# A change to a kernel

A Trainium2 kernel in Tile. Each change is traced through the code before it is run; then its result is given, and at the end why.

## The inputs

From the reference program:

~~~python
D_MODEL = 2048
BATCH = 1
SEQ = 512
DEPTH = 1
ATTN_WIDTH = D_MODEL // 2
HEAD_DIM_ATTN = 128
N_HEADS_ATTN = ATTN_WIDTH // HEAD_DIM_ATTN
DILATION_PATTERNS = ((128, 1), (512, 4), (2048, 16))
RET_WIDTH = D_MODEL // 2
N_HEADS_RET = 4
RET_V_DIM = RET_WIDTH // N_HEADS_RET
RET_QK_DIM = RET_V_DIM // 2
RET_CHUNK = 128
MIX_WIDTH = ATTN_WIDTH + RET_WIDTH
IN_SPLIT_SIZES = (ATTN_WIDTH, ATTN_WIDTH, ATTN_WIDTH, ATTN_WIDTH,
                  N_HEADS_RET * RET_QK_DIM, N_HEADS_RET * RET_QK_DIM, RET_WIDTH, RET_WIDTH)
IN_PROJ_WIDTH = sum(IN_SPLIT_SIZES)
IN_SPLIT_IDX = tuple(int(i) for i in np.cumsum(IN_SPLIT_SIZES)[:-1])
NORM_EPS = 1e-6
MASK_VALUE = -1e30
kernel_name = "hybrid_dilated_attn_retention_encoder"
_drawn_inputs = setup_inputs
def setup_inputs(seed: int = 0) -> dict:
    key = jax.random.key(seed)
    ks = jax.random.split(key, 10)
    f32 = jnp.float32
    x = jax.random.normal(ks[0], (BATCH, SEQ, D_MODEL), f32)
    c = jax.random.normal(ks[1], (BATCH, D_MODEL), f32)
    norm_gain = 1.0 + 0.02 * jax.random.normal(ks[2], (DEPTH, D_MODEL), f32)
    w_ada = 0.5 * D_MODEL ** -0.5 * jax.random.normal(ks[3], (DEPTH, D_MODEL, 3 * D_MODEL), f32)
    b_ada = 0.02 * jax.random.normal(ks[4], (DEPTH, 3 * D_MODEL), f32)
    w_in = D_MODEL ** -0.5 * jax.random.normal(ks[5], (DEPTH, D_MODEL, IN_PROJ_WIDTH), f32)
    w_out = MIX_WIDTH ** -0.5 * jax.random.normal(ks[6], (DEPTH, MIX_WIDTH, D_MODEL), f32)
    gamma = 1.0 - jnp.exp2(-5.0 - jnp.arange(N_HEADS_RET, dtype=f32))
    base_logit = jnp.log(gamma) - jnp.log1p(-gamma)
    ret_decay_logit_f = base_logit[None] + 0.1 * jax.random.normal(ks[7], (DEPTH, N_HEADS_RET), f32)
    ret_decay_logit_b = base_logit[None] + 0.1 * jax.random.normal(ks[8], (DEPTH, N_HEADS_RET), f32)
    final_gain = 1.0 + 0.02 * jax.random.normal(ks[9], (D_MODEL,), f32)
    return {"x": x, "c": c, "norm_gain": norm_gain, "w_ada": w_ada, "b_ada": b_ada,
            "w_in": w_in, "w_out": w_out, "ret_decay_logit_f": ret_decay_logit_f,
            "ret_decay_logit_b": ret_decay_logit_b, "final_gain": final_gain}
def setup_inputs(seed=0):
    import zlib
    import numpy as np
    out = dict(_drawn_inputs(seed))
    spreads = {}
    factors = {'norm_gain': 8.0, 'b_ada': 3.662, 'final_gain': 2.789}
    for name, (base, spread) in spreads.items():
        noise = np.random.default_rng([zlib.crc32(name.encode()), seed]).standard_normal(out[name].shape)
        drawn = base * np.exp(spread * noise) if base else spread * noise
        out[name] = __import__('jax').numpy.asarray(drawn.astype(out[name].dtype))
    for name, factor in factors.items():
        out[name] = (out[name] * factor).astype(out[name].dtype)
    return out
~~~

## The kernel

This version passes the check below.

~~~python
import math
from contextlib import ExitStack
import concourse.bass as bass
import concourse.tile as tile
from concourse import mybir
from concourse.masks import make_identity
from concourse._compat import with_exitstack
F32 = mybir.dt.float32
F32R = mybir.dt.float32r
I32 = mybir.dt.int32
AF = mybir.ActivationFunctionType
ALU = mybir.AluOpType
AX = mybir.AxisListType
PSUM = bass.MemoryType.PSUM
P = 128
D = 2048
S = 512
NT = S // P
NK = D // P
HD = 128
N_HEADS_A = 8
N_HEADS_R = 4
RET_V = 256
EPS = 1e-6
SLOPES = [2.0 ** (-8.0 * (h + 1.0) / N_HEADS_A) for h in range(N_HEADS_A)]
SCALE = HD ** -0.5
MASK = -1e30
TW = 2 * S - P
OFF = S - P
OFF_QA, OFF_KA, OFF_VA, OFF_ZA = 0, 1024, 2048, 3072
OFF_QR, OFF_KR, OFF_VR, OFF_ZR = 4096, 4608, 5120, 6144
UC = 256
CHUNKS = [1, 2, 2, 3, 4, 4]
N_PERSIST = 2
RAW, WB, LOOK, EB, YB = 3, 3, 2, 1, 20
@with_exitstack
def trunk_kernel(ctx, tc, x, c, norm_gain, w_ada, b_ada, w_in, w_out, dec_f, dec_b, final_gain, out):
    nc = tc.nc
    x2, o2 = x[0], out[0]
    wi, wo, wa = w_in[0], w_out[0], w_ada[0]
    const = ctx.enter_context(tc.tile_pool(name="const", bufs=1))
    wp = ctx.enter_context(tc.tile_pool(name="wp", bufs=2))
    psP = ctx.enter_context(tc.tile_pool(name="psP", bufs=4, space=PSUM))
    ps_scope = ExitStack()
    psA = ps_scope.enter_context(tc.tile_pool(name="psA", bufs=3, space=PSUM))
    psM = ps_scope.enter_context(tc.tile_pool(name="psM", bufs=1, space=PSUM))
    small = ctx.enter_context(tc.tile_pool(name="small", bufs=8))
    def bank(pool, nm):
        return pool.tile([P, 512], F32, tag="b", name=nm)
    def f32(ap):
        return ap.bitcast(F32)
    def raw_tile():
        return wp.tile([P, 1024], F32, tag="raw", name="raw", bufs=RAW)
    def rsqrt_mean(dst, ss, inv_n, n):
        ms = small.tile([P, 4], F32, tag="ms", name="ms")
        nc.vector.tensor_scalar(ms[:, :n], ss, inv_n, EPS, op0=ALU.mult, op1=ALU.add)
        nc.gpsimd.tensor_tensor(dst, ms[:, :n], mhalf[:, :n], op=ALU.pow)
    def mm3(o, lh, ll, rh, rl, start, stop):
        nc.tensor.matmul(o, lh, rh, start=start, stop=False, skip_group_check=True)
        nc.tensor.matmul(o, lh, rl, start=False, stop=False, skip_group_check=True)
        nc.tensor.matmul(o, ll, rh, start=False, stop=stop, skip_group_check=True)
    c_row = const.tile([NK, P], F32, name="c_row")
    nc.sync.dma_start(c_row, c.rearrange("b (k p) -> (b k) p", p=P))
    hp_scope = ExitStack()
    hp = hp_scope.enter_context(tc.tile_pool(name="hp", bufs=1, side="right"))
    hh = [hp.tile([P, S], F32R, name=f"hh{k}") for k in range(NK)]
    hl = [hp.tile([P, S], F32R, name=f"hl{k}") for k in range(NK)]
    xn_scope = ExitStack()
    xp = xn_scope.enter_context(tc.tile_pool(name="xp", bufs=1, side="right"))
    aap = xn_scope.enter_context(tc.tile_pool(name="aap", bufs=2, side="right"))
    ident = const.tile([P, P], F32, name="ident")
    make_identity(nc, ident)
    ones = const.tile([P, P], F32, name="ones")
    nc.gpsimd.memset(ones, 1.0)
    mhalf = const.tile([P, 4], F32, name="mhalf")
    nc.gpsimd.memset(mhalf, -0.5)
    mln2 = const.tile([P, 1], F32, name="mln2")
    nc.gpsimd.memset(mln2, -math.log(2.0))
    ps0 = bank(psM, "ps0")
    nc.tensor.transpose(ps0[:, 0:NK], c_row, ident[0:NK, 0:NK])
    ct = const.tile([P, NK], F32, name="ct")
    ce = const.tile([P, NK], F32, name="ce")
    nc.scalar.activation(ce, ps0[:, 0:NK], AF.Exp, scale=-1.0)
    nc.vector.tensor_scalar_add(ce, ce, 1.0)
    nc.vector.reciprocal(ce, ce)
    nc.vector.tensor_tensor(ct, ps0[:, 0:NK], ce, op=ALU.mult)
    av = const.tile([P, NK], F32, name="av")
    sv = const.tile([P, NK], F32, name="sv")
    md = const.tile([P, 2 * NK], F32, name="md")
    def ada_pieces(k0, nk):
        n = nk * P
        acc = aap.tile([P, 2, 4 * P], F32, tag="aacc", name="aacc")
        npc = max(1, 1024 // (2 * n))
        def piece(kr, npc):
            raw = aap.tile([P, 1024], F32, tag="araw", name="araw", bufs=4)
            rv = raw[:, : npc * 2 * n].rearrange("p (a b f) -> p a b f", a=npc, b=2)
            src = wa[kr * P : (kr + npc) * P, 0 : 2 * D].rearrange(
                "(a p) (b f) -> p a b f", p=P, b=2
            )[:, :, :, k0 * P : k0 * P + n]
            if npc == 1:
                nc.sync.dma_start(rv[:, 0], src[:, 0])
            else:
                for b in range(2):
                    nc.sync.dma_start(rv[:, :, b], src[:, :, b])
            for a in range(npc):
                if kr + a == 0:
                    nc.vector.tensor_scalar_mul(acc[:, :, :n], rv[:, a], ct[:, 0:1])
                else:
                    nc.vector.scalar_tensor_tensor(
                        acc[:, :, :n], rv[:, a], ct[:, kr + a : kr + a + 1], acc[:, :, :n],
                        op0=ALU.mult, op1=ALU.add,
                    )
        def sums():
            ks = slice(k0, k0 + nk)
            for b in range(2):
                ps = bank(psM, "psm")
                for j in range(nk):
                    nc.tensor.transpose(ps[:, j * P : (j + 1) * P], acc[:, b, j * P : (j + 1) * P], ident)
                for j in range(nk):
                    junk = aap.tile([P, P], F32, tag="junk", name="junk")
                    col = b * NK + k0 + j
                    nc.scalar.activation(
                        junk, ps[:, j * P : (j + 1) * P], AF.Identity, accum_out=md[:, col : col + 1]
                    )
            nc.vector.tensor_tensor(sv[:, ks], md[:, ks], bg[:, ks], op=ALU.add)
            sl = slice(NK + k0, NK + k0 + nk)
            nc.vector.tensor_tensor(av[:, ks], md[:, sl], bg[:, sl], op=ALU.add)
            nc.vector.tensor_tensor(av[:, ks], av[:, ks], bg[:, 32 + k0 : 32 + k0 + nk], op=ALU.mult)
        def make_h(k):
            ps = bank(psM, "psx")
            for t in range(NT):
                nc.tensor.transpose(ps[:, t * P : (t + 1) * P], xn[t][:, k * P : (k + 1) * P], ident)
            tmp = aap.tile([P, S], F32, tag="ht", name="ht")
            for dst in (hh[k], tmp):
                nc.scalar.activation(
                    dst, ps, AF.Identity, scale=av[:, k : k + 1], bias=sv[:, k : k + 1]
                )
            nc.vector.tensor_tensor(hl[k], tmp, f32(hh[k]), op=ALU.subtract)
        return (
            [(lambda kr=kr: piece(kr, npc)) for kr in range(0, NK, npc)]
            + [sums]
            + [(lambda k=k: make_h(k)) for k in range(k0, k0 + nk)]
        )
    nxt = ada_pieces(0, CHUNKS[0])
    for f in nxt[: -1 - CHUNKS[0]]:
        f()
    bg_row = const.tile([48, P], F32, name="bg_row")
    nc.sync.dma_start(bg_row[0:32, :], b_ada[:, 0 : 2 * D].rearrange("b (k p) -> (b k) p", p=P))
    nc.sync.dma_start(bg_row[32:48, :], norm_gain.rearrange("b (k p) -> (b k) p", p=P))
    dec = const.tile([P, 8], F32, name="dec")
    nc.tensor.transpose(ps0[:, 64:112], bg_row, ident[0:48, 0:48])
    bg = const.tile([P, 48], F32, name="bg")
    nc.vector.tensor_copy(bg, ps0[:, 64:112])
    nc.vector.tensor_scalar_add(bg[:, 16:32], bg[:, 16:32], 1.0)
    ssx = const.tile([P, NT, 2], F32, name="ssx")
    rsx = const.tile([P, NT], F32, name="rsx")
    xn = []
    cuts = [(0, 1024, D)] * (NT - 1) + [(0, 1536, D)]
    for t in range(NT):
        xt = xp.tile([P, D], F32, name=f"xt{t}")
        for a, b in zip(cuts[t], cuts[t][1:]):
            nc.sync.dma_start(xt[:, a:b], x2[t * P : (t + 1) * P, a:b])
        xn.append(xt)
    for t in range(NT):
        for h, (a, b) in enumerate(zip(cuts[t], cuts[t][1:])):
            sq = aap.tile([P, 1536], F32, tag="sq", name="sq", bufs=1)
            nc.scalar.activation(sq[:, : b - a], xn[t][:, a:b], AF.Square, accum_out=ssx[:, t, h : h + 1])
        ms = small.tile([P, 2], F32, tag="ms2", name="ms2", bufs=2)
        nc.vector.tensor_scalar(ms[:, 0:1], ssx[:, t, 0:1], 1.0 / D, EPS, op0=ALU.mult, op1=ALU.add)
        nc.vector.scalar_tensor_tensor(
            ms[:, 1:2], ssx[:, t, 1:2], 1.0 / D, ms[:, 0:1], op0=ALU.mult, op1=ALU.add
        )
        nc.gpsimd.tensor_tensor(rsx[:, t : t + 1], ms[:, 1:2], mhalf[:, 0:1], op=ALU.pow)
        for a, b in ((0, 256), (256, 1024), (1024, D)) if t == NT - 1 else ((0, D),):
            nc.vector.tensor_scalar_mul(xn[t][:, a:b], xn[t][:, a:b], rsx[:, t : t + 1])
    for f in nxt[-1 - CHUNKS[0] :]:
        f()
    dec = const.tile([P, 8], F32, name="dec")
    nc.sync.dma_start(dec[:, 0:4], dec_f[0:1, :].to_broadcast([P, 4]))
    nc.sync.dma_start(dec[:, 4:8], dec_b[0:1, :].to_broadcast([P, 4]))
    dlt = const.tile([P, TW], F32, name="dlt")
    lcn = const.tile([P, TW], F32, name="lcn")
    lg = const.tile([P, 8], F32, name="lg")
    nlg = const.tile([P, 8], F32, name="nlg")
    def table_pieces(scratch):
        V = nc.vector
        t2 = scratch[:, 0:TW]
        tf = scratch[:, TW : 2 * TW]
        ti = tf.bitcast(I32)
        def p0():
            nc.gpsimd.iota(ti, pattern=[[1, TW]], base=-OFF, channel_multiplier=-1)
            V.tensor_copy(dlt, ti)
            nc.scalar.activation(lcn, dlt, AF.Abs)
        def p1():
            V.tensor_single_scalar(t2, lcn, 256.0, op=ALU.is_le)
            V.tensor_single_scalar(lcn, lcn, 64.0, op=ALU.is_le)
        def p2():
            V.tensor_single_scalar(ti, ti, 15, op=ALU.bitwise_and)
            V.scalar_tensor_tensor(lcn, ti, 0.0, lcn, op0=ALU.is_equal, op1=ALU.add)
        def p3():
            V.tensor_single_scalar(ti, ti, 3, op=ALU.bitwise_and)
            V.scalar_tensor_tensor(t2, ti, 0.0, t2, op0=ALU.is_equal, op1=ALU.mult)
        def p4():
            V.tensor_tensor(lcn, lcn, t2, op=ALU.add)
            V.tensor_scalar(t2, lcn, 2.0, math.log(2.0), op0=ALU.is_equal, op1=ALU.mult)
        def p5():
            V.tensor_scalar(tf, lcn, 3.0, math.log(3.0), op0=ALU.is_equal, op1=ALU.mult)
            V.tensor_tensor(t2, t2, tf, op=ALU.add)
        def p6():
            V.tensor_scalar(tf, lcn, 0.0, MASK, op0=ALU.is_equal, op1=ALU.mult)
            V.tensor_tensor(lcn, t2, tf, op=ALU.add)
        def p7():
            e8 = small.tile([P, 8], F32, tag="e8", name="e8", bufs=1)
            z8 = small.tile([P, 8], F32, tag="z8", name="z8", bufs=1)
            q8 = small.tile([P, 8], F32, tag="q8", name="q8", bufs=1)
            nc.scalar.activation(e8, dec, AF.Abs)
            nc.scalar.activation(e8, e8, AF.Exp, scale=-1.0)
            V.tensor_scalar_add(z8, e8, 2.0)
            V.reciprocal(z8, z8)
            V.tensor_tensor(z8, z8, e8, op=ALU.mult)
            V.tensor_tensor(q8, z8, z8, op=ALU.mult)
            V.memset(lg, 1.0 / 19.0)
            for n in range(17, 0, -2):
                V.tensor_tensor(lg, lg, q8, op=ALU.mult)
                V.tensor_scalar_add(lg, lg, 1.0 / n)
            V.tensor_tensor(lg, lg, z8, op=ALU.mult)
            V.tensor_single_scalar(e8, dec, 0.0, op=ALU.min)
            V.scalar_tensor_tensor(lg, lg, -2.0, e8, op0=ALU.mult, op1=ALU.add)
            V.tensor_scalar_mul(nlg, lg, -1.0)
        return [p0, p1, p2, p3, p4, p5, p6, p7]
    yp = ctx.enter_context(tc.tile_pool(name="yp", bufs=YB))
    ytiles = [None] * NK
    def y_new(k):
        ytiles[k] = yp.tile([P, S], F32, tag="y", name=f"y{k}")
        return ytiles[k]
    queue = []
    pending = []
    def conv(src, n):
        hi = wp.tile([P, 512], F32R, tag="whi", name="whi", bufs=WB)
        lo = wp.tile([P, 512], F32R, tag="wlo", name="wlo", bufs=WB)
        dh, dl = hi[:, :n], lo[:, :n]
        if len(src.shape) == 3:
            dh = dh.rearrange("p (k f) -> p k f", k=src.shape[1])
            dl = dl.rearrange("p (k f) -> p k f", k=src.shape[1])
        nc.scalar.copy(dh, src)
        nc.vector.tensor_tensor(dl, src, f32(dh), op=ALU.subtract)
        return hi, lo
    def shared_conv(c0s, k0, nk):
        m = len(c0s)
        lo_c = min(c0s)
        st = {}
        def cv(j):
            if "raw" not in st:
                raw = raw_tile()
                rv = raw[:, : nk * m * UC].rearrange("p (k f) -> p k f", k=nk)
                nc.sync.dma_start(
                    rv,
                    wi[k0 * P : (k0 + nk) * P, lo_c : lo_c + m * UC].rearrange("(k p) f -> p k f", p=P),
                )
                st["raw"] = rv
            off = (c0s[j] - lo_c) // UC
            if nk == 1:
                if off // 2 not in st:
                    a, b = off // 2 * 512, min(off // 2 * 512 + 512, m * UC)
                    st[off // 2] = conv(st["raw"][:, 0, a:b], b - a)
                w = st[off // 2]
                o = off % 2 * UC
                return w[0][:, o : o + UC], w[1][:, o : o + UC]
            return conv(st["raw"][:, :, off * UC : (off + 1) * UC], nk * UC)
        return [(lambda j=j: cv(j)) for j in range(m)]
    def run_queue():
        while queue:
            f = queue.pop(0)
            if f is None:
                return
            f()
    def feed(item):
        pending.append((item, item["conv"]()))
        if len(pending) > LOOK:
            flush_one()
    def flush_one():
        item, wt = pending.pop(0)
        item["mm"](wt)
        run_queue()
    def flush():
        while pending:
            flush_one()
    def unit_items(mode, c0, k0, nk, pss, start, stop, post, cvf=None):
        items = []
        hold = {}
        ks = list(range(k0, k0 + nk))
        for a in range(0, nk, 2):
            kk = ks[a : a + 2]
            def cv(a=a, kk=kk):
                if a % 4 == 0:
                    m = min(4, nk - a)
                    raw = raw_tile()
                    nc.sync.dma_start(
                        raw[:, : m * UC].rearrange("p (k f) -> p k f", k=m),
                        wi[(k0 + a) * P : (k0 + a + m) * P, c0 : c0 + UC].rearrange(
                            "(k p) f -> p k f", p=P
                        ),
                    )
                    hold["raw"] = raw
                return conv(hold["raw"][:, (a % 4) * UC : (a % 4 + len(kk)) * UC], len(kk) * UC)
            def mm(wt, kk=kk, last=(a + 2 >= nk)):
                if "ps" not in hold:
                    hold["ps"] = pss()
                ps = hold["ps"]
                wh = wt[0].rearrange("p (k f) -> p k f", f=UC)
                wl = wt[1].rearrange("p (k f) -> p k f", f=UC)
                if mode == "T":
                    for ft in range(2):
                        fs = slice(ft * P, (ft + 1) * P)
                        for j, k in enumerate(kk):
                            mm3(
                                ps[ft], wh[:, j, fs], wl[:, j, fs], hh[k], hl[k],
                                start and k == k0, stop and k == k0 + nk - 1,
                            )
                else:
                    for t in range(NT):
                        o = ps[t // 2][:, (t % 2) * UC : (t % 2 + 1) * UC]
                        ts = slice(t * P, (t + 1) * P)
                        for j, k in enumerate(kk):
                            mm3(
                                o, hh[k][:, ts], hl[k][:, ts], wh[:, j, :], wl[:, j, :],
                                start and k == k0 and t % 2 == 0, stop and k == k0 + nk - 1,
                            )
                if last:
                    post(ps)
            items.append({"conv": cvf or cv, "mm": mm})
        return items
    pools = {}
    cur = {}
    def split(hi, lo, src, scale=1.0):
        nc.scalar.activation(hi, src, AF.Copy, scale=scale)
        if scale == 1.0:
            nc.vector.tensor_tensor(lo, src, f32(hi), op=ALU.subtract)
        else:
            nc.vector.scalar_tensor_tensor(lo, src, scale, f32(hi), op0=ALU.mult, op1=ALU.subtract)
    def ev_split(key, scale, g):
        def ev(srcs):
            for i in range(2):
                h = pools["w"].tile([P, 512], F32R, tag=f"{key}h{i}", name=f"{key}h{i}", bufs=1)
                l = pools["w"].tile([P, 512], F32R, tag=f"{key}l{i}", name=f"{key}l{i}", bufs=1)
                split(h, l, srcs[i], scale)
                cur[f"{key}h{i}", g], cur[f"{key}l{i}", g] = h, l
        return ev
    def ev_v(g):
        def ev(srcs):
            h = pools["w"].tile([P, NT, UC], F32R, tag="vh", name="vh", bufs=2)
            l = pools["w"].tile([P, NT, UC], F32R, tag="vl", name="vl", bufs=2)
            for i in range(2):
                split(
                    h[:, 2 * i : 2 * i + 2, :].rearrange("p t f -> p (t f)"),
                    l[:, 2 * i : 2 * i + 2, :].rearrange("p t f -> p (t f)"),
                    srcs[i],
                )
            cur["vh", g], cur["vl", g] = h, l
        return ev
    def ev_z(g):
        def ev(srcs):
            for i in range(2):
                s = pools["w"].tile([P, 512], F32, tag=f"g{i}", name=f"g{i}", bufs=2)
                e = pools["w"].tile([P, 512], F32, tag="e", name="e", bufs=EB)
                nc.scalar.activation(s, srcs[i], AF.Exp, bias=mln2)
                nc.scalar.activation(e, srcs[i], AF.Abs)
                nc.scalar.activation(e, e, AF.Tanh, scale=0.5)
                nc.vector.scalar_tensor_tensor(s, s, 0.5, srcs[i], op0=ALU.min, op1=ALU.mult)
                nc.vector.scalar_tensor_tensor(s, e, 1.0, s, op0=ALU.add, op1=ALU.mult)
                cur[f"g{i}", g] = s
        return ev
    def pair_units(g):
        return {
            "q": ("T", OFF_QA + g * UC, ev_split("q", SCALE, g)),
            "k": ("T", OFF_KA + g * UC, ev_split("k", 1.0, g)),
            "v": ("N", OFF_VA + g * UC, ev_v(g)),
            "z": ("T", OFF_ZA + g * UC, ev_z(g)),
        }
    def attention(hd, i2):
        st = {}
        def begin():
            for n in ("qh", "ql", "kh", "kl", "g"):
                st[n] = cur[f"{n}{i2}", hd // 2]
            st["vh"], st["vl"] = cur["vh", hd // 2], cur["vl", hd // 2]
            wk = pools["w"]
            ad = wk.tile([P, TW], F32, tag="tab", name="ad", bufs=1)
            nc.scalar.activation(ad, dlt, AF.Abs, scale=SLOPES[hd])
            nc.vector.tensor_tensor(ad, lcn, ad, op=ALU.subtract)
            st["ad"] = ad
            st["pth"] = wk.tile([P, NT, S], F32R, tag="pth", name="pth", bufs=1)
            st["ptl"] = wk.tile([P, NT, S], F32R, tag="ptl", name="ptl", bufs=1)
        def scores(tiles):
            wk = pools["w"]
            pts = []
            for i in tiles:
                qs = slice(i * P, (i + 1) * P)
                sp = bank(psA, "sp")
                mm3(sp, st["qh"][:, qs], st["ql"][:, qs], st["kh"], st["kl"], True, True)
                pt = wk.tile([P, S], F32, tag="p", name="pt", bufs=2)
                nm = small.tile([P, 1], F32, tag="nm", name="nm")
                den = small.tile([P, 1], F32, tag="den", name="den")
                nc.vector.tensor_tensor_reduce(
                    pt, sp, st["ad"][:, OFF - P * i : OFF - P * i + S], -1.0, 3.0e38, ALU.add, ALU.min, nm
                )
                nc.scalar.activation(pt, pt, AF.Exp, scale=-1.0, bias=nm, accum_out=den)
                pts.append((pt, den))
            for pt, den in pts:
                nc.vector.reciprocal(den, den)
                nc.vector.tensor_scalar_mul(pt, pt, den)
            st["p"] = list(zip(tiles, pts))
        def trans():
            for i, (pt, den) in st["p"]:
                qs = slice(i * P, (i + 1) * P)
                tp_ = bank(psA, "tp")
                for j in range(NT):
                    nc.tensor.transpose(tp_[:, j * P : (j + 1) * P], pt[:, j * P : (j + 1) * P], ident)
                tv = tp_.rearrange("p (j t) -> p j t", j=NT)
                nc.scalar.copy(st["pth"][:, :, qs], tv)
                nc.vector.tensor_tensor(
                    st["ptl"][:, :, qs], tv, f32(st["pth"][:, :, qs]), op=ALU.subtract
                )
        def pv():
            op = bank(psA, "op")
            es = slice(i2 * P, (i2 + 1) * P)
            for j in range(NT):
                mm3(
                    op, st["vh"][:, j, es], st["vl"][:, j, es],
                    st["pth"][:, j, :], st["ptl"][:, j, :], j == 0, j == NT - 1,
                )
            nc.vector.tensor_tensor(y_new(hd), op, st["g"], op=ALU.mult)
        return [
            begin, lambda: scores((0, 1)), None, None, trans, lambda: scores((2, 3)), None, None,
            trans, None, None, pv, None,
        ]
    def retention(r, i2, part="all"):
        st = {}
        def begin():
            for n in ("qh", "ql", "kh", "kl"):
                st[n] = cur[f"{n}{i2}", 10 + r // 2]
            st["vh"], st["vl"] = cur["vh", 20 + r], cur["vl", 20 + r]
            wk = pools["w"]
            dt = wk.tile([P, TW], F32, tag="tab", name="dt", bufs=1)
            nc.vector.tensor_scalar_mul(dt, dlt, lg[:, r : r + 1])
            nc.vector.scalar_tensor_tensor(
                dt, dlt, nlg[:, 4 + r : 5 + r], dt, op0=ALU.mult, op1=ALU.min
            )
            nc.scalar.activation(dt, dt, AF.Exp)
            nc.vector.scalar_tensor_tensor(dt, dlt, 0.0, dt, op0=ALU.is_equal, op1=ALU.add)
            st["dt"] = dt
            st["pth"] = wk.tile([P, NT, S], F32R, tag="pth", name="pth", bufs=1)
            st["ptl"] = wk.tile([P, NT, S], F32R, tag="ptl", name="ptl", bufs=1)
            st["ss"] = small.tile([P, 4], F32, tag="ss", name="ss")
            st["ops"] = []
        def scores(tiles):
            wk = pools["w"]
            for j in tiles:
                js = slice(j * P, (j + 1) * P)
                sp = bank(psA, "sp")
                mm3(sp, st["kh"][:, js], st["kl"][:, js], st["qh"], st["ql"], True, True)
                pt = wk.tile([P, S], F32, tag="p", name="pt", bufs=2)
                nc.vector.tensor_tensor(pt, sp, st["dt"][:, OFF - P * j : OFF - P * j + S], op=ALU.mult)
                nc.scalar.copy(st["pth"][:, j, :], pt)
                nc.vector.tensor_tensor(st["ptl"][:, j, :], pt, f32(st["pth"][:, j, :]), op=ALU.subtract)
        def pv(b):
            op = bank(psA, "op")
            st["ops"].append(op)
            for i in (2 * b, 2 * b + 1):
                o = op[:, (i % 2) * RET_V : (i % 2 + 1) * RET_V]
                ts = slice(i * P, (i + 1) * P)
                for j in range(NT):
                    mm3(
                        o, st["pth"][:, j, ts], st["ptl"][:, j, ts], st["vh"][:, j, :], st["vl"][:, j, :],
                        j == 0 and i % 2 == 0, j == NT - 1,
                    )
                sc = pools["w"].tile([P, RET_V], F32, tag="yn", name="sc", bufs=2)
                nc.scalar.activation(sc, o, AF.Square, accum_out=st["ss"][:, i : i + 1])
            if b == 1:
                st["rs"] = small.tile([P, 4], F32, tag="rs", name="rs")
                rsqrt_mean(st["rs"], st["ss"], 1.0 / RET_V, 4)
        def fin():
            tps = [bank(psA, "tp") for _ in range(2)]
            for i in range(NT):
                o = st["ops"][i // 2][:, (i % 2) * RET_V : (i % 2 + 1) * RET_V]
                gsrc = cur[f"g{i // 2}", 20 + r][:, (i % 2) * RET_V : (i % 2 + 1) * RET_V]
                yn = pools["w"].tile([P, RET_V], F32, tag="yn", name="yn", bufs=2)
                nc.vector.scalar_tensor_tensor(
                    yn, o, st["rs"][:, i : i + 1], gsrc, op0=ALU.mult, op1=ALU.mult
                )
                for f in range(2):
                    nc.tensor.transpose(
                        tps[f][:, i * P : (i + 1) * P], yn[:, f * P : (f + 1) * P], ident
                    )
            for f in range(2):
                y = y_new(8 + 2 * r + f)
                if f:
                    nc.scalar.copy(y, tps[f])
                else:
                    nc.vector.tensor_copy(y, tps[f])
        first = [
            begin, lambda: scores((0, 1)), None, lambda: scores((2, 3)), None, None,
            lambda: pv(0), None, lambda: pv(1), None,
        ]
        return first, [fin, None]
    pu = [pair_units(g) for g in range(4)]
    ph1 = [pu[0][n] for n in "qkvz"] + [pu[1][n] for n in "qkvz"] + [pu[2][n] for n in "qkvz"]
    NU = len(ph1)
    persist = [[bank(psP, "pp") for _ in range(2)] for u in range(N_PERSIST)]
    accs = {}
    begun = set()
    keep_now = {}
    GROUPS = [[0], [1], [2, 6, 10], [3, 7, 11], [4, 8], [5, 9]]
    ORDER = [u for g in GROUPS for u in g]
    for u in range(N_PERSIST, NU):
        accs[u] = [yp.tile([P, 512], F32, tag="y", name=f"acc{u}_{i}") for i in range(2)]
    k0 = 0
    for ci, nk in enumerate(CHUNKS):
        lastc = ci == len(CHUNKS) - 1
        nxt = []
        if not lastc:
            n2 = CHUNKS[ci + 1]
            parts = [min(4, n2 - i) for i in range(0, n2, 4)]
            for i, p in enumerate(parts):
                nxt += ada_pieces(k0 + nk + sum(parts[:i]), p)
        if lastc:
            xn_scope.close()
            wk_scope = ExitStack()
            pools["w"] = wk_scope.enter_context(tc.tile_pool(name="wk", bufs=1))
            nxt = table_pieces(pools["w"].tile([P, NT * S], F32, tag="pth", name="tabs", bufs=1))
        items = []
        order = ORDER
        if (len(CHUNKS) - 1 - ci) % 2:
            order = order[::-1]
        if lastc:
            order = list(range(NU))
        cvs = {}
        if nk <= 2:
            for g in GROUPS:
                per = 4 // nk
                for i in range(0, len(g), per):
                    part = g[i : i + per]
                    for u, f in zip(part, shared_conv([ph1[u][1] for u in part], k0, nk)):
                        cvs[u] = f
        loose = [u for u in order if u >= N_PERSIST]
        kept, keep_now = keep_now, {} if lastc else {loose[-1]: None}
        for u in order:
            mode, c0, ev = ph1[u]
            def post(ps, u=u, ev=ev):
                if u in keep_now:
                    keep_now[u] = ps
                    return
                if u >= N_PERSIST:
                    for i in range(2):
                        if u not in begun:
                            nc.scalar.copy(accs[u][i], ps[i])
                        else:
                            nc.vector.tensor_tensor(accs[u][i], accs[u][i], ps[i], op=ALU.add)
                    begun.add(u)
                if lastc:
                    src = accs[u] if u >= N_PERSIST else ps
                    if u < 4:
                        ev(src)
                    else:
                        queue.append(lambda: ev(src))
                    if u % 4 == 3:
                        for i in range(2):
                            queue.extend(attention(2 * (u // 4) + i, i))
            if u < N_PERSIST:
                pss = lambda u=u: persist[u]
                start, stop = ci == 0, lastc
            elif u in kept:
                pss = lambda u=u, kept=kept: kept[u]
                start, stop = False, u not in keep_now
            else:
                pss = lambda: [bank(psA, "pw") for _ in range(2)]
                start, stop = True, u not in keep_now
            items += unit_items(mode, c0, k0, nk, pss, start, stop, post, cvs.get(u))
        done = 0
        for n, it in enumerate(items):
            feed(it)
            upto = min(len(nxt), n + 1 if lastc else (len(nxt) * (n + 1) + len(items) - 1) // len(items))
            for f in nxt[done:upto]:
                f()
            done = upto
        flush()
        k0 += nk
    ps_scope.close()
    psA = ctx.enter_context(tc.tile_pool(name="psB", bufs=4, space=PSUM))
    held = []
    def whole(mode, c0, post):
        def pss():
            while len(held) > 1:
                f = queue.pop(0)
                if f is not None:
                    f()
            held.append(c0)
            return [bank(psP, "pp") for _ in range(2)]
        for it in unit_items(mode, c0, 0, NK, pss, True, True, post):
            feed(it)
    def run_unit(unit, after=()):
        mode, c0, ev = unit
        def post(ps):
            def evac():
                ev(ps)
                held.pop(0)
            queue.append(evac)
            queue.extend(after)
        whole(mode, c0, post)
    def heads(g):
        return attention(2 * g, 0) + attention(2 * g + 1, 1)
    run_unit(pu[3]["v"])
    run_unit(pu[3]["z"])
    run_unit(pu[3]["q"])
    run_unit(pu[3]["k"], heads(3))
    rq = [("T", OFF_QR + i * UC, ev_split("q", 1.0, 10 + i)) for i in range(2)]
    rk = [("T", OFF_KR + i * UC, ev_split("k", SCALE, 10 + i)) for i in range(2)]
    rv = [("N", OFF_VR + i * UC, ev_v(20 + i)) for i in range(4)]
    rz = [("N", OFF_ZR + i * UC, ev_z(20 + i)) for i in range(4)]
    ra = [retention(r, r % 2) for r in range(4)]
    run_unit(rv[0])
    run_unit(rz[0])
    run_unit(rq[0])
    run_unit(rk[0], ra[0][0] + ra[0][1])
    run_unit(rv[1])
    run_unit(rz[1], ra[1][0] + ra[1][1])
    run_unit(rv[2])
    run_unit(rq[1])
    run_unit(rk[1], ra[2][0])
    run_unit(rz[2], ra[2][1])
    run_unit(rv[3], ra[3][0])
    run_unit(rz[3], ra[3][1])
    def out_items(c0, n, pss, post):
        items = []
        hold = {}
        per = 1024 // n
        for k in range(0, NK, 512 // n):
            kk = list(range(k, k + 512 // n))
            def cv(kk=kk):
                if kk[0] % per == 0:
                    raw = raw_tile()
                    nc.sync.dma_start(
                        raw.rearrange("p (k f) -> p k f", k=per),
                        wo[kk[0] * P : (kk[0] + per) * P, c0 : c0 + n].rearrange("(k p) f -> p k f", p=P),
                    )
                    hold["raw"] = raw
                return conv(hold["raw"][:, (kk[0] % per) * n : (kk[0] % per) * n + 512], 512)
            def mm(wt, kk=kk):
                if "ps" not in hold:
                    hold["ps"] = pss()
                wh = wt[0].rearrange("p (k f) -> p k f", f=n)
                wl = wt[1].rearrange("p (k f) -> p k f", f=n)
                for t in range(NT):
                    ts = slice(t * P, (t + 1) * P)
                    for j, k in enumerate(kk):
                        o, st_ = hold["ps"][t]
                        mm3(
                            o, yh[k][:, ts], yl[k][:, ts], wh[:, j, :], wl[:, j, :],
                            k == 0 and st_, k == NK - 1,
                        )
                if kk[-1] == NK - 1:
                    post([o for o, _ in hold["ps"]])
            items.append({"conv": cv, "mm": mm})
        return items
    def post_g(dg, outs):
        for t in range(NT):
            queue.extend([lambda t=t: finish(t, dg * 512, 512, outs[t], dg), None])
    yh, yl = [], []
    g0 = out_items(0, 512, lambda: [(bank(psP, "po"), True) for _ in range(NT)], lambda o: post_g(0, o))
    first = g0[:LOOK]
    wts = [it["conv"]() for it in first]
    flush()
    hp_scope.close()
    opA = ctx.enter_context(tc.tile_pool(name="opA", bufs=1, side="right"))
    for k in range(NK):
        yh.append(opA.tile([P, S], F32R, name=f"yh{k}"))
        yl.append(opA.tile([P, S], F32R, name=f"yl{k}"))
    def ysplit(k):
        nc.scalar.copy(yh[k], ytiles[k])
        nc.vector.tensor_tensor(yl[k], ytiles[k], f32(yh[k]), op=ALU.subtract)
    for k in range(4):
        ysplit(k)
    pending.extend(zip(first, wts))
    ny = 4
    for it in g0[LOOK:]:
        if not queue:
            break
        feed(it)
        first.append(it)
        ysplit(ny)
        ny += 1
    while queue:
        run_queue()
    wk_scope.close()
    opB = ctx.enter_context(tc.tile_pool(name="opB", bufs=1))
    res = []
    for t in range(NT):
        res.append(opB.tile([P, D], F32, name=f"res{t}"))
    fbc = opB.tile([P, D], F32, name="fbc")
    ssf = opB.tile([P, NT, 5], F32, name="ssf")
    sst = opB.tile([P, NT], F32, name="sst")
    rsf = opB.tile([P, NT], F32, name="rsf")
    def load_res(t):
        nc.sync.dma_start(res[t], x2[t * P : (t + 1) * P, :])
    def load_fg():
        nc.sync.dma_start(fbc, final_gain.rearrange("(a d) -> a d", a=1).to_broadcast([P, D]))
    gb = {}
    def gate_pieces(h):
        st = {}
        def piece(kr):
            if kr == 0:
                st["acc"] = opB.tile([P, 512], F32, tag="gacc", name="gacc", bufs=2)
                st["row"] = opB.tile([1, 512], F32, tag="grow", name="grow", bufs=1)
                nc.sync.dma_start(st["row"], b_ada[0:1, 2 * D + h * 512 : 2 * D + (h + 1) * 512])
            a = st["acc"]
            raw = opB.tile([P, 1024], F32, tag="graw", name="graw", bufs=2)
            nc.sync.dma_start(
                raw.rearrange("p (a f) -> p a f", a=2),
                wa[kr * P : (kr + 2) * P, 2 * D + h * 512 : 2 * D + (h + 1) * 512].rearrange(
                    "(a p) f -> p a f", p=P
                ),
            )
            for i in range(2):
                rv_ = raw[:, i * 512 : (i + 1) * 512]
                if kr + i == 0:
                    nc.vector.tensor_scalar_mul(a, rv_, ct[:, 0:1])
                else:
                    nc.vector.scalar_tensor_tensor(
                        a, rv_, ct[:, kr + i : kr + i + 1], a, op0=ALU.mult, op1=ALU.add
                    )
        def row():
            nc.vector.tensor_tensor(st["acc"][0:1, :], st["acc"][0:1, :], st["row"], op=ALU.add)
        def total():
            ps = bank(psP if h in (1, 3) else psA, "psg")
            nc.tensor.matmul(ps, ones, st["acc"], start=True, stop=True)
            gb[h] = opB.tile([P, 512], F32, tag="gbc", name="gbc", bufs=2)
            nc.scalar.copy(gb[h], ps)
        return [(lambda kr=kr: piece(kr)) for kr in range(0, NK, 2)] + [row], total
    def finish(t, c0, n, ps, slot):
        cs = slice(c0, c0 + n)
        gsl = gb[c0 // 512][:, c0 % 512 : c0 % 512 + n]
        tmp = opB.tile([P, 512], F32, tag="otmp", name="otmp", bufs=3)
        nc.vector.tensor_tensor(tmp[:, :n], ps, gsl, op=ALU.mult)
        nc.vector.tensor_tensor(res[t][:, cs], res[t][:, cs], tmp[:, :n], op=ALU.add)
        nc.scalar.activation(tmp[:, :n], res[t][:, cs], AF.Square, accum_out=ssf[:, t, slot : slot + 1])
        nc.vector.tensor_tensor(res[t][:, cs], res[t][:, cs], fbc[:, cs], op=ALU.mult)
    def store(t):
        nc.vector.reduce_sum(sst[:, t : t + 1], ssf[:, t, :], axis=AX.X)
        rsqrt_mean(rsf[:, t : t + 1], sst[:, t : t + 1], 1.0 / D, 1)
        for j, (eng, q) in enumerate(
            ((nc.vector, nc.sync), (nc.scalar, nc.scalar), (nc.vector, nc.sync), (nc.gpsimd, nc.gpsimd))
        ):
            v = res[t][:, j * 512 : (j + 1) * 512]
            if eng is nc.scalar:
                nc.scalar.activation(v, v, AF.Copy, scale=rsf[:, t : t + 1])
            else:
                eng.tensor_scalar_mul(v, v, rsf[:, t : t + 1])
            q.dma_start(o2[t * P : (t + 1) * P, j * 512 : (j + 1) * 512], v)
    def run_items(items, side):
        done = 0
        for n, it in enumerate(items):
            feed(it)
            upto = min(len(side), (len(side) * (n + 1) + len(items) - 1) // len(items))
            for f in side[done:upto]:
                f()
            done = upto
    side = [lambda k=k: ysplit(k) for k in range(ny, NK)]
    gate = [gate_pieces(dg) for dg in range(4)]
    ld = [lambda t=t: load_res(t) for t in range(NT)] + [load_fg]
    def last_load(k, i):
        if i == 0:
            raw = raw_tile()
            nc.sync.dma_start(
                raw.rearrange("p (k f) -> p k f", k=4),
                wo[k * P : (k + 4) * P, 1792:2048].rearrange("(k p) f -> p k f", p=P),
            )
            gb["raw"] = raw
        raw = gb["raw"]
        hi = yp.tile([P, 512], F32R, tag="y", name="lhi")
        lo = yp.tile([P, 512], F32R, tag="y", name="llo")
        nc.scalar.copy(hi, raw[:, i * 512 : (i + 1) * 512])
        nc.vector.tensor_tensor(lo, raw[:, i * 512 : (i + 1) * 512], f32(hi), op=ALU.subtract)
        keep.append((hi.rearrange("p (k f) -> p k f", k=2), lo.rearrange("p (k f) -> p k f", k=2)))
    keep = []
    ll = [lambda k=k, i=i: last_load(k, i) for k in range(0, NK, 4) for i in range(2)]
    mix = [f for pair in zip(gate[0][0], ld + [None] * 4) for f in pair if f is not None]
    sides = [
        side + mix + gate[1][0][:3] + [gate[0][1]],
        gate[1][0][3:] + gate[2][0][:3] + [gate[1][1]] + gate[2][0][3:6],
        gate[2][0][6:] + gate[3][0][:3] + [gate[2][1]] + gate[3][0][3:] + ll[:2] + [gate[3][1]],
        ll[2:],
    ]
    run_items(g0[len(first):], sides[0])
    for dg in (1, 2):
        own = psP if dg == 2 else psA
        run_items(
            out_items(
                dg * 512, 512, lambda own=own: [(bank(own, "po"), True) for _ in range(NT)],
                lambda o, dg=dg: post_g(dg, o),
            ),
            sides[dg],
        )
    def halves():
        b = [bank(psA, "po") for _ in range(2)]
        return [(b[t // 2][:, (t % 2) * 256 : (t % 2 + 1) * 256], t % 2 == 0) for t in range(NT)]
    def post3(outs):
        for t in range(NT):
            queue.extend([lambda t=t: finish(t, 1536, 256, outs[t], 3), None])
    run_items(out_items(1536, 256, halves, post3), sides[3])
    flush()
    while queue:
        run_queue()
    for t in range(NT):
        ts = slice(t * P, (t + 1) * P)
        ps = bank(psP, "po")[:, :256]
        for k in range(NK):
            wh, wl = keep[k // 2]
            mm3(ps, yh[k][:, ts], yl[k][:, ts], wh[:, k % 2, :], wl[:, k % 2, :], k == 0, k == NK - 1)
        finish(t, 1792, 256, ps, 4)
        store(t)
_INS = ["x", "c", "norm_gain", "w_ada", "b_ada", "w_in", "w_out",
        "ret_decay_logit_f", "ret_decay_logit_b", "final_gain"]
def kernel(**inputs):
    import numpy as _np
    import concourse.bacc as _bacc
    import concourse.tile as _tile
    from concourse import mybir as _mybir
    from concourse.bass_utils import run_bass_kernel_spmd as _run
    nc = _bacc.Bacc("TRN2", target_bir_lowering=False, num_devices=1)
    arrays, args = {}, []
    for name in _INS:
        a = _np.ascontiguousarray(inputs[name])
        arrays[f"in_{name}_dram"] = a
        args.append(nc.dram_tensor(f"in_{name}_dram", a.shape, _mybir.dt.from_np(a.dtype), kind="ExternalInput").ap())
    args.append(nc.dram_tensor("out_0_dram", (1, S, D), F32, kind="ExternalOutput").ap())
    with _tile.TileContext(nc) as tc:
        trunk_kernel(tc, *args)
    r = _run(nc, [arrays], core_ids=[0])
    return r.results[0]["out_0_dram"]
~~~

## The check

Each version is built for the chip and then run in the instruction-level simulator with its race detector on. The run must end, and the outputs must be finite and agree with the reference within bounds. A version can fail by a data race, a semaphore race, a deadlock, NaN or inf, wrong values, a read of memory that it has not written, or a refusal by the build. The simulator fills memory that was never written with NaN and refuses most reads of bytes that still belong to an earlier tile. Tile gives a tile its slot at its first write; tiles of one tag take their slots in the order in which the code first writes them, while other ready work may be reordered; a deadlock over slots is found when the kernel is built.

## Change 1, to the kernel above

~~~diff
--- before.py
+++ after.py
@@ -30,7 +30,7 @@
 OFF_QA, OFF_KA, OFF_VA, OFF_ZA = 0, 1024, 2048, 3072
 OFF_QR, OFF_KR, OFF_VR, OFF_ZR = 4096, 4608, 5120, 6144
 UC = 256
-CHUNKS = [1, 2, 2, 3, 4, 4]
+CHUNKS = [1, 2, 3, 3, 3, 4]
 N_PERSIST = 2
 RAW, WB, LOOK, EB, YB = 3, 3, 2, 1, 20
 @with_exitstack
~~~

### Trace

1. The diff has one hunk. `CHUNKS` goes from `[1, 2, 2, 3, 4, 4]` to `[1, 2, 3, 3, 3, 4]`. It touches the k ranges of the six chunks, the tiles `hh`/`hl` per chunk, `ada_pieces` (tags `aacc`, `araw`, `junk`, `ht`; columns of `md`, `sv`, `av`), the choice of `shared_conv` or `cv` (tags `raw`, `whi`, `wlo`), and the starts and stops in the `psP` and `psA` banks. No allocation shape or `bufs` is edited.

2. Coverage: the sum is 1+2+3+3+3+4 = 16 = `NK`. The starts are k0 = 0, 1, 3, 6, 9, 12. Before they were 0, 1, 3, 5, 8, 12. The last chunk still covers 12..15 and the first still covers 0. The length stays 6, so `(len(CHUNKS) - 1 - ci) % 2` gives the same order in each chunk.

3. Is every `hh[k]` written before its matmuls? During chunk ci, `ada_pieces(k0 + nk + sum(parts[:i]), p)` gets (1,2), (3,3), (6,3), (9,3), (12,4). These are exactly the next chunks. At the last item `upto` equals `len(nxt)`: in ci=1 there are 12 items and 16+1+3 = 20 pieces, and (20*12+11)//12 = 20. All `make_h` calls are therefore traced before the next chunk's first `feed`.

4. `ada_pieces(3, 3)`: n = 384, `npc = max(1, 1024 // 768)` = 1, and `rv` uses 768 of 1024 columns. The source slice is 384..767 in each half. `acc[:, :, :384]` is initialised at kr = 0 and accumulated to kr = 15. Does `sums` read anything unwritten? It transposes j = 0..2, writing 384 columns of the bank, and reads those three blocks. `md` columns are 3..5 and 19..21; `bg` reads 3..5, 19..21 and 35..37, all within 48 columns written by the `bg` copy. The call for (12,4) has n = 512 and fills `acc` exactly. Closed.

5. Chunk ci=2 now leaves the `if nk <= 2` branch, so `cvs` is empty and `cvf or cv` picks `cv`. First unit: a=0 gives m = 3, one DMA of rows 384..767 into `raw[:, :768]`, and conv reads 0..511. At a=2, kk = [5], `a % 4` is 2, `hold["raw"]` exists, and conv reads 512..767, which the DMA wrote. Only 256 columns of `whi`/`wlo` are written. In `mm`, `enumerate(kk)` gives j = 0 only, so columns 256..511 are never read. `last` is false at a=0 (2 >= 3) and true at a=2 (4 >= 3), so `post` runs once. Chunks 3 and 4 act alike with k0 = 6 and 9.

6. Could weight slots deadlock? `pending` reaches three before `flush_one`, matching `WB` = 3; the next conv comes after the oldest item's `mm` in code order. A `raw` spans two adjacent items of one unit, so three slots cover it. Shared raws of chunk 1 are converted by that chunk's end. In chunk 1, parts [2,6] and [10] use at most 2*2*256 = 1024 columns, which fits.

7. Kept banks: the orders run reversed, forward, reversed, forward, reversed, then `range(NU)`. Chunk 0 keeps unit 2, and chunk 1's first loose unit is 2. Chunk 1 keeps 9, and chunk 2 begins with 9. Chunk 4 keeps 2, and chunk 5 runs 0, 1, 2. While two of the three `psA` banks are held, only persistent units run, and these use `psP`. No allocation lies between a kept unit and its next use, since psM serves `make_h`.

8. Accumulation over kept banks: the second chunk has `start` False, so with k = 3..5 it adds to the open sums. For mode "N", start is set only at `t % 2 == 0` of the first k; the Trainium skill on PSUM says such a `first_mm` clears the bank's bits, so the other half's first matmul overwrites. A start at k0 with three k's behaves so too: j = 0 of t = 1 is after all of t = 0, and no later start hits that bank. Persistent units start only at ci = 0 and stop at the last chunk. `begun` is set at each first `post`, and a kept unit's return precedes it, so its first evacuation is still the copy.

9. Space: `acc` is `4 * P` wide whatever nk is, `araw` is 1024, `raw` is 1024, and the 20 `yp` accumulators are unchanged. No space grows. `xn_scope.close()` comes with all sixteen `make_h` traced, and `table_pieces` has 8 pieces over 24 items, as the last chunk's nk is still 4.

10. Weighing: only the fp32 summation grouping changes. No fault was found. The riskiest new access is the third k tile's half-filled weight tile in chunks 2 and 4, closed by `for j, k in enumerate(kk)` with one entry. The forecast is a pass.

Verdict before the run: it passes the check (chance of passing: 95 in 100).

### Result

The version passed the check.

## Why change 1 passed

A near version deadlocked:

~~~text
DeadlockException: Deadlock detected!
Tile ad_3117 (needed by I-3118, InstActivation from kernel.py::388) is waiting for a slot of tag 'tab' of pool 'wk' (bufs=1); all of that tag's slots are held by ad_2825.
Tile raw_2789 (needed by I-2790, InstDMACopy from kernel.py::256) is waiting for a slot of tag 'raw' (without tag= or offset=, a tile's tag is its name) of pool 'wp' (bufs=3); all of that tag's slots are held by raw_2693, raw_2721, raw_2749.
Tile qh0_3416 (needed by I-3418, InstActivation from kernel.py::336) is waiting for a slot of tag 'qh0' (without tag= or offset=, a tile's tag is its name) of pool 'wk' (bufs=1); all of that tag's slots are held by qh0_2711.
[cut]
~~~

From that version to this one:

~~~diff
--- before.py
+++ after.py
@@ -31,5 +31,5 @@
 OFF_QR, OFF_KR, OFF_VR, OFF_ZR = 4096, 4608, 5120, 6144
 UC = 256
-CHUNKS = [1, 2, 3, 4, 4, 2]
+CHUNKS = [1, 2, 3, 3, 3, 4]
 N_PERSIST = 2
 RAW, WB, LOOK, EB, YB = 3, 3, 2, 1, 20
~~~

The fragile place is the list's last entry. When `lastc` holds, `order = list(range(NU))` replaces the group order, while `if nk <= 2:` decides whether units share a `raw`. With 4 as the last entry that branch is skipped, so `cvf or cv` gives each unit its own load, converted by its two adjacent items.

With 2 as the last entry, `per = 4 // nk` is 2 and the shared pairs are [2, 6], [3, 7], [4, 8] and [5, 9], but the units run 0 to 11. Units 2, 3 and 4 fill the three `RAW` slots, and each slot stays held until unit 6, 7 or 8 is converted. Unit 5 needs a fourth load first. The message shows this: `raw_2789` waits on `raw_2693`, `raw_2721` and `raw_2749`. These are likely units 5 and 2, 3, 4, because `qh0_2711`, unit 0's result, falls just after unit 2's load. The `ad` and `qh0` waits are likely downstream.

The rule comes from the check's text: tiles of one tag are first written in code order, so unit 6's `whi` cannot go ahead of unit 5's. Early chunks still share, safely: `ORDER`, forward or reversed, keeps each group's units adjacent.

On a chip. No chip run of this version is shown, and a pass in the simulator leaves that open.

The trace in hindsight. The forecast was right. Step 5 follows the new three-k chunks correctly, and step 9 notes that the last chunk's nk is still 4, but uses it only for the table pieces. Step 8's "j = 0 of t = 1 is after all of t = 0" holds only within a unit's first item: the third k's t = 0 matmuls come in the next item, after t = 1, but without a start, so the step's conclusion stands. Step 6 is too weak: "Shared raws of chunk 1 are converted by that chunk's end" would hold in code order for the deadlocked version's last chunk too; what matters is how many other loads come in between. It also omits chunk 0's shared loads. Step 10's "chunks 2 and 4" is right for the new accesses, since chunk 3 already had three k tiles before the change. The build settles the slot doubts for this version, and the run settles the value doubts in the simulator.

To carry over. When a change to a chunk list moves a chunk across a size threshold that turns on shared loads, compare the order in which that chunk visits the sharers with the number of load slots.
